# A change to a kernel

A Trainium2 kernel in Tile. Each change is traced through the code before it is run; then its result is given, and at the end why.

## The inputs

From the reference program:

~~~python
D_MODEL = 1024
BATCH = 1
SEQ = 2048
DEPTH = 1
CHUNK = 64
Q_BLOCK = 128
MEM_LEN = 256
FOX_HEAD_DIM = 64
FOX_WIDTH = 3 * D_MODEL // 8
FOX_HEADS = FOX_WIDTH // FOX_HEAD_DIM
MLSTM_HEADS = 4
MLSTM_WIDTH = 3 * D_MODEL // 8
MLSTM_HEAD_DIM = MLSTM_WIDTH // MLSTM_HEADS
MEM_HEADS = 4
MEM_WIDTH = D_MODEL // 4
MEM_HEAD_DIM = MEM_WIDTH // MEM_HEADS
MIX_WIDTH = FOX_WIDTH + MLSTM_WIDTH + MEM_WIDTH
CONV_WIDTH = 4
LN_EPS = 1e-5
DEEPNORM_ALPHA = (2.0 * DEPTH) ** 0.25
DEEPNORM_BETA = (8.0 * DEPTH) ** -0.25
IN_SPLITS = (FOX_WIDTH, FOX_WIDTH, FOX_WIDTH, FOX_HEADS, FOX_WIDTH,
             MLSTM_WIDTH, MLSTM_WIDTH, MLSTM_WIDTH, MLSTM_HEADS, MLSTM_HEADS, MLSTM_WIDTH, MLSTM_WIDTH,
             MEM_WIDTH, MEM_WIDTH)
IN_COLS = sum(IN_SPLITS)
kernel_name = "fox_mlstm_memory_hybrid_deepnorm"
_first_inputs = setup_inputs
~~~

The reference program's inputs, by name, type and shape:

~~~text
x: float32 [1, 2048, 1024]
mem: float32 [1, 256, 1024]
w_in: float32 [1, 1024, 3982]
fox_f_bias: float32 [1, 6]
mlstm_conv_w: float32 [1, 4, 768]
mlstm_conv_b: float32 [1, 768]
mlstm_i_bias: float32 [1, 4]
mlstm_f_bias: float32 [1, 4]
mlstm_norm_g: float32 [1, 384]
w_mem_kv: float32 [1, 1024, 512]
w_out: float32 [1, 1024, 1024]
ln_g: float32 [1, 1024]
ln_b: float32 [1, 1024]
~~~

## The kernel

This version passes the check below.

~~~python
import math
from contextlib import ExitStack
import numpy as np
import concourse.bass as bass
import concourse.tile as tile
from concourse import mybir
from concourse.masks import make_identity
from concourse._compat import with_exitstack
F32 = mybir.dt.float32
F32R = mybir.dt.float32r
BF16 = mybir.dt.bfloat16
AF = mybir.ActivationFunctionType
ALU = mybir.AluOpType
AX = mybir.AxisListType
PSUM = bass.MemoryType.PSUM
DRAM = bass.MemoryType.DRAM
P = 128
D = 1024
T = 2048
KT = D // P
BLK = 512
NBLK = T // BLK
FH, FD = 6, 64
LH, LD = 4, 96
LW = LH * LD
MH = 4
NMEM = 256
EPS = 1e-5
ALPHA = 2.0 ** 0.25
NEG = -1e30
KAPPA_INV = 4.0 * math.sqrt(LD)
O_FQ, O_FK, O_FV, O_FF, O_FZ = 0, 384, 768, 1152, 1158
O_MQ, O_MK, O_MV, O_MI, O_MF, O_MO, O_MZ = 1542, 1926, 2310, 2694, 2698, 2702, 3086
O_RQ, O_RZ = 3470, 3726
def _cols():
    r = lambda a, n: list(range(a, a + n))
    groups = [r(O_FF, 6) + r(O_MF, 4) + r(O_MI, 4) + r(O_RZ, 256)]
    groups += [r(O_RQ, 128), r(O_RQ + 128, 128)]
    groups += [r(O_MQ + 128 * j, 128) for j in range(3)]
    groups += [r(O_MK + 128 * j, 128) for j in range(3)]
    rows = r(O_MV, LW) + r(O_MO, LW) + r(O_MZ, LW)
    groups += [rows[288 * j:288 * (j + 1)] for j in range(4)]
    for p in range(FH // 2):
        for h in (2 * p, 2 * p + 1):
            groups.append(r(O_FQ + 64 * h, 64) + r(O_FK + 64 * h, 64))
        groups.append(r(O_FV + 128 * p, 128) + r(O_FZ + 128 * p, 128))
    return groups
GROUPS = _cols()
G_GATE, G_RQ, G_LQK, G_LROW, G_FOX = 0, 1, 3, 9, 13
MGROUPS = [list(range(0, 128)), list(range(128, 256)), list(range(256, 512))]
def _offsets(groups):
    off, o = [], 0
    for g in groups:
        off.append(o)
        o += KT * len(g)
    return off, o
W_OFF, W_TOT = _offsets(GROUPS)
M_OFF, M_TOT = _offsets(MGROUPS)
@with_exitstack
def kernel_body(ctx: ExitStack, tc: tile.TileContext, xt, x, wg, memt, wm, wo, cw, gb, ng, lg, lb, out):
    nc = tc.nc
    PE, ACT, DVE, POOL, SP = nc.tensor, nc.scalar, nc.vector, nc.gpsimd, nc.sync
    def pool(name, bufs, space=None):
        kw = {"space": space} if space is not None else {}
        return ctx.enter_context(tc.tile_pool(name=name, bufs=bufs, **kw))
    cp = pool("const", 1)
    sp = pool("sb", 2)
    pp = pool("ps", 1, PSUM)
    dp = pool("dram", 1, DRAM)
    BUFS = dict(x=16, raw=3, w=5, kb=5, qb=3, v=8, p=2, ph=2, pl=3, acc=2, ot=1, zs=4, tz=2, y=2,
                ta=6, cst=2, st=2, mx=2, pj=2, o=1, ms=1, sm=3, gs=6)
    n = [0]
    def sb(shape, dt, tag, name=None):
        n[0] += 1
        return sp.tile(shape, dt, tag=tag, name=f"{name or tag}_{n[0]}", bufs=BUFS[tag])
    def ps(tag):
        n[0] += 1
        return pp.tile([P, 512], F32, tag=tag, name=f"{tag}_{n[0]}", bufs=BUFS[tag])
    def const(shape, dt, name):
        return cp.tile(shape, dt, tag=name, name=name)
    def dram(shape, dt, name):
        return dp.tile(shape, dt, tag=name, name=name)
    mm = PE.matmul
    def dma(out, in_):
        fix = lambda a: a.bitcast(F32) if a.dtype == F32R else a
        SP.dma_start(out=fix(out), in_=fix(in_))
    ident = const([P, P], F32, "ident")
    make_identity(nc, ident)
    ident_r = const([P, P], F32R, "ident_r")
    DVE.tensor_copy(ident_r, ident)
    ident_b = const([P, P], BF16, "ident_b")
    DVE.tensor_copy(ident_b, ident)
    stack2 = const([P, 64], F32, "stack2")
    DVE.tensor_tensor(stack2, ident[:, 0:64], ident[:, 64:128], op=ALU.add)
    twos = const([P, 1], F32, "twos")
    POOL.memset(twos, 2.0)
    mrow_b = const([P, P], BF16, "mrow_b")
    POOL.memset(mrow_b, 0.0)
    POOL.affine_select(mrow_b, mrow_b, pattern=[[-1, P]], compare_op=ALU.is_ge, fill=NEG, base=0,
                       channel_multiplier=1)
    mcol_b = const([P, 2, P], BF16, "mcol_b")
    POOL.memset(mcol_b[:, 0, :], NEG)
    POOL.memset(mcol_b[:, 1, :], 0.0)
    POOL.affine_select(mcol_b[:, 1, :], mcol_b[:, 1, :], pattern=[[1, P]], compare_op=ALU.is_ge, fill=NEG,
                       base=0, channel_multiplier=-1)
    ones_c = const([FH, 1], F32, "ones_c")
    POOL.memset(ones_c, 1.0)
    mhalf = const([P, LH], F32, "mhalf")
    POOL.memset(mhalf, -0.5)
    gb_sb = const([P, 14], F32, "gb_sb")
    dma(out=gb_sb, in_=gb.partition_broadcast(P))
    ng_sb = const([P, LW], F32, "ng_sb")
    cw_sb = const([P, 6, 5], F32, "cw_sb")
    zero_r = const([2, NMEM], F32R, "zero_r")
    POOL.memset(zero_r.bitcast(F32), 0.0)
    tail = const([P, 6, 3], F32, "tail")
    POOL.memset(tail, 0.0)
    cc = const([FH, 1], F32, "ccarry")
    POOL.memset(cc, 0.0)
    mcar = const([LH, 1], F32, "mcarry")
    POOL.memset(mcar, 0.0)
    NKM, NQM = 5, 3
    KMB = [const([P, BLK], F32R, f"km{i}") for i in range(NKM)]
    QMB = [const([P, BLK], F32R, f"qm{i}") for i in range(NQM)]
    for t_ in KMB + QMB:
        POOL.memset(t_.bitcast(F32)[64:68, :], 1.0)
    rot = {"k": 0, "q": 0}
    def km_next():
        rot["k"] += 1
        return KMB[(rot["k"] - 1) % NKM]
    def qm_next():
        rot["q"] += 1
        return QMB[(rot["q"] - 1) % NQM]
    qk_scr = [dram([2 * LW, BLK], F32, f"qk_scr{b}") for b in range(NBLK)]
    row_scr = [dram([P, LH * 97 + 2 * LW], F32, f"row_scr{t}") for t in range(T // P)]
    c_scr = [dram([FH, 2, BLK], F32, f"c_scr{b}") for b in range(NBLK)]
    m_scr = [dram([LH, BLK], F32, f"m_scr{b}") for b in range(NBLK)]
    d_scr = [dram([LH, 4], F32, f"d_scr{b}") for b in range(NBLK)]
    y_scr = [dram([BLK, D], F32, f"y_scr{b}") for b in range(NBLK)]
    km_scr = {}
    kb_scr = {}
    v_scr = {}
    def split(raw, dst_hi, dst_lo):
        ACT.copy(dst_hi, raw)
        DVE.tensor_tensor(dst_lo, raw, dst_hi.bitcast(F32), op=ALU.subtract)
    def load_w(src, off, ncol):
        hi, lo = [], []
        nk = 8 if ncol == 128 else 4
        for k0 in range(0, KT, nk):
            raw = sb([P, 1152], F32, "raw")
            dma(out=raw[:, 0:nk * ncol], in_=src[:, off + k0 * ncol:off + (k0 + nk) * ncol])
            h = sb([P, 1152], F32R, "w", "wh")
            l = sb([P, 1152], F32R, "w", "wl")
            split(raw[:, 0:nk * ncol], h[:, 0:nk * ncol], l[:, 0:nk * ncol])
            hi.append(h)
            lo.append(l)
        def acc(part, k):
            t_ = (hi if part == 0 else lo)[k // nk]
            return t_[:, (k % nk) * ncol:(k % nk + 1) * ncol]
        return acc
    xs = {}
    def load_x(b):
        hi, lo = [], []
        for k0 in range(0, KT, 2):
            raw = sb([P, 1152], F32, "raw")
            dma(out=raw[:, 0:1024], in_=xt[b, :, k0 * BLK:(k0 + 2) * BLK])
            h = sb([P, 1024], F32R, "x", "xh")
            l = sb([P, 1024], F32R, "x", "xl")
            split(raw[:, 0:1024], h, l)
            hi.append(h)
            lo.append(l)
        xs[b] = lambda part, k: (hi if part == 0 else lo)[k // 2][:, (k % 2) * BLK:(k % 2 + 1) * BLK]
    PASSES = ((0, 0), (0, 1), (1, 0))
    def proj_cols(w, xa, nfree=BLK):
        t_ = ps("pj")
        for k in range(KT):
            for i, (a, b) in enumerate(PASSES):
                mm(t_[:, 0:nfree], w(a, k), xa(b, k), start=(k == 0 and i == 0), stop=(k == KT - 1 and i == 2))
        return t_
    def proj_rows(w, xa, c0, dst):
        for k in range(KT):
            for i, (a, b) in enumerate(PASSES):
                mm(dst, xa(a, k)[:, c0:c0 + P], w(b, k), start=(k == 0 and i == 0), stop=(k == KT - 1 and i == 2))
    def make_q(src):
        qm, qb = qm_next(), sb([P, BLK], F32R, "qb")
        ACT.activation(qm[0:64, :], src, AF.Copy, scale=0.125)
        DVE.scalar_tensor_tensor(qb[64:128, :], src, 0.125, qm[0:64, :].bitcast(F32), op0=ALU.mult,
                                 op1=ALU.subtract)
        dma(out=qb[0:64, :], in_=qm[0:64, :])
        return qm, qb
    def make_k(src, nk, lo_part):
        km, kb = km_next(), sb([P, BLK], F32R, "kb")
        ACT.copy(kb[64:128, 0:nk], src)
        if lo_part:
            ACT.copy(km[0:64, 0:nk], src)
            DVE.tensor_tensor(kb[0:64, 0:nk], src, km[0:64, 0:nk].bitcast(F32), op=ALU.subtract)
        else:
            DVE.tensor_tensor(kb[0:64, 0:nk], src, kb[64:128, 0:nk].bitcast(F32), op=ALU.subtract)
            dma(out=km[0:64, 0:nk], in_=kb[64:128, 0:nk])
        return km, kb
    def att_max(it):
        qm, ks, diag = it["qm"], it["ks"], it["diag"]
        npc = len(ks)
        m4 = sb([P, 4], F32, "sm", "m4")
        if not diag:
            km = ks[0][0]
            for s2 in range(2):
                t_ = ps("mx")
                for s in range(2):
                    mm(t_[:, s * 256:(s + 1) * 256], qm[0:64, (2 * s2 + s) * P:(2 * s2 + s + 1) * P],
                       km[0:64, 0:NMEM], start=True, stop=True)
                DVE.tensor_reduce(m4[:, 2 * s2:2 * s2 + 2], t_.rearrange("p (s k) -> p s k", s=2), axis=AX.X,
                                  op=ALU.max)
        else:
            mp = sb([P, 4, NBLK], F32, "sm", "mp")
            for s in range(4):
                for i, (km, kb, nk) in enumerate(ks):
                    dg = i == npc - 1
                    t_ = ps("mx")
                    ncol = (s + 1) * P if dg else BLK
                    w_ = max(256, ncol)
                    mm(t_[:, 0:w_], qm[0:66, s * P:(s + 1) * P], km[0:66, 0:w_], start=True, stop=not dg)
                    if dg:
                        mm(t_[:, s * P:(s + 1) * P], ident_b, mrow_b, start=False, stop=True)
                    DVE.reduce_max(mp[:, s, i:i + 1], t_[:, 0:ncol], axis=AX.X)
            if npc > 1:
                DVE.reduce_max(m4, mp[:, :, 0:npc], axis=AX.X)
            else:
                m4 = mp[:, :, 0]
        r8 = sb([P, 2, 4], F32R, "sm", "r8")
        DVE.tensor_scalar(r8[:, 0, :], m4, -1.0, None, op0=ALU.mult)
        DVE.scalar_tensor_tensor(r8[:, 1, :], m4, -1.0, r8[:, 0, :].bitcast(F32), op0=ALU.mult, op1=ALU.subtract)
        t_ = ps("ms")
        PE.transpose(t_.bitcast(F32R)[0:8, 0:P], r8.rearrange("p a b -> p (a b)"), ident_r)
        rr = sb([8, P], F32R, "sm", "rr")
        DVE.tensor_copy(rr, t_[0:8, 0:P])
        for i in range(2):
            dma(out=qm[66 + i:67 + i, :], in_=rr[4 * i:4 * i + 4, :])
    def att_sum(it):
        qm, qb, ks, diag, vget = it["qm"], it["qb"], it["ks"], it["diag"], it["v"]
        o = ps("o")
        chunks = []
        for i in reversed(range(len(ks))):
            km, kb, nk = ks[i]
            dg = diag and i == len(ks) - 1
            for j in range(nk // P):
                chunks.append((km, kb, j, i, min(j * P, 256) if dg else 0, dg))
        hold = diag and len(ks) == 1
        acc = None
        for ci, (km, kb, j, i, q0, dg) in enumerate(chunks):
            nq = BLK - q0
            last = ci == len(chunks) - 1
            st = ps("st")
            kc = slice(j * P, (j + 1) * P)
            mm(st[:, 0:nq], km[0:68, kc], qm[0:68, q0:BLK], start=True, stop=False)
            if dg and j < 3:
                mm(st[:, 0:P], ident_b, mcol_b[:, 1, :], start=False, stop=False)
            elif dg:
                mm(st[:, 0:256], ident_b, mcol_b.rearrange("p a b -> p (a b)"), start=False, stop=False)
            mm(st[:, 0:nq], kb[:, kc], qb[:, q0:BLK], start=False, stop=True)
            p_ = sb([P, BLK], F32, "acc" if ci == 0 else "p")
            ph = sb([P, BLK], F32R, "ph")
            pl = sb([P, BLK], F32R, "pl")
            ACT.activation(p_[:, 0:nq], st[:, 0:nq], AF.Exp)
            ACT.copy(ph[:, 0:nq], p_[:, 0:nq])
            DVE.tensor_tensor(pl[:, 0:nq], p_[:, 0:nq], ph[:, 0:nq].bitcast(F32), op=ALU.subtract)
            v_ = vget(i, j)
            mm(o[:, q0:BLK], v_, ph[:, 0:nq], start=(ci == 0), stop=False)
            if hold and ci == 0:
                held = (v_, pl)
            else:
                mm(o[:, q0:BLK], v_, pl[:, 0:nq], start=False, stop=last and not hold)
            if ci == 0:
                acc = p_
            else:
                POOL.tensor_tensor(acc[:, q0:BLK], acc[:, q0:BLK], p_[:, 0:nq], op=ALU.add)
        if hold:
            mm(o, held[0], held[1], start=False, stop=True)
        ot = sb([P, BLK], F32, "ot")
        ACT.copy(ot, o)
        t_ = ps("ms")
        for s in range(4):
            mm(t_[:, s * 64:(s + 1) * 64], ot[:, s * P:(s + 1) * P], stack2, start=True, stop=True)
        for s in range(4):
            mm(t_[:, 256 + s:257 + s], acc[:, s * P:(s + 1) * P], twos, start=True, stop=True)
        rec = sb([P, 4], F32, "sm", "rec")
        DVE.reciprocal(rec, t_[:, 256:260])
        yt = it["y"]
        DVE.tensor_tensor(yt, t_[:, 0:256].rearrange("p (s d) -> p s d", s=4),
                          rec.unsqueeze(2).broadcast_to([P, 4, 64]), op=ALU.mult)
        DVE.tensor_tensor(yt, yt, it["zs"], op=ALU.mult)
    def put_y(b, col, ytile, w_):
        dma(out=y_scr[b][:, col:col + w_].rearrange("(s p) c -> p s c", p=P), in_=ytile)
    def gates(hf, g14):
        f10 = g14[:, :, 0:10]
        def small(name):
            return sb([P, 8, 10], F32, "gs", name)
        nx, ax, e, z2, h_ = (small(s) for s in ("nx", "ax", "e", "z2", "hh"))
        z = ax
        DVE.tensor_scalar(nx, f10, 0.0, None, op0=ALU.min)
        DVE.scalar_tensor_tensor(ax, f10, -1.0, f10, op0=ALU.mult, op1=ALU.max)
        ACT.activation(e, ax, AF.Exp, scale=-1.0)
        DVE.tensor_scalar(z, e, 2.0, None, op0=ALU.add)
        DVE.reciprocal(z2, z)
        DVE.tensor_tensor(z, e, z2, op=ALU.mult)
        DVE.tensor_tensor(z2, z, z, op=ALU.mult)
        DVE.tensor_scalar(h_, z2, 1.0 / 17.0, None, op0=ALU.mult)
        for d_ in (15, 13, 11, 9, 7, 5, 3):
            DVE.scalar_tensor_tensor(h_, h_, 1.0 / d_, z2, op0=ALU.add, op1=ALU.mult)
        DVE.scalar_tensor_tensor(h_, h_, 1.0, z, op0=ALU.add, op1=ALU.mult)
        res = []
        lsps = []
        for bi in range(2):
            lsp = sb([P, 4, 68], F32, "tz", "lsp")
            bs = slice(4 * bi, 4 * bi + 4)
            POOL.memset(lsp, 0.0)
            DVE.scalar_tensor_tensor(lsp[:, :, 0:6], h_[:, bs, 0:6], -2.0, nx[:, bs, 0:6], op0=ALU.mult, op1=ALU.add)
            DVE.scalar_tensor_tensor(lsp[:, :, 32:36], h_[:, bs, 6:10], -2.0, nx[:, bs, 6:10], op0=ALU.mult,
                                     op1=ALU.add)
            DVE.tensor_copy(lsp[:, :, 64:68], g14[:, bs, 10:14])
            lsps.append(lsp)
        for bi in range(2):
            b = 2 * hf + bi
            lsp = lsps[bi]
            t_ = ps("ms")
            for s in range(4):
                PE.transpose(t_[0:68, s * P:(s + 1) * P], lsp[:, s, :], ident)
            crow = sb([FH, BLK], F32, "ta", "crow")
            DVE.tensor_tensor_scan(crow, ones_c.broadcast_to([FH, BLK]), t_[0:6, :], cc, op0=ALU.mult, op1=ALU.add)
            DVE.tensor_copy(cc, crow[:, BLK - 1:BLK])
            nch = sb([FH, BLK], F32R, "ta", "nch")
            ncl = sb([FH, BLK], F32R, "ta", "ncl")
            DVE.tensor_scalar(nch, crow, -1.0, None, op0=ALU.mult)
            DVE.scalar_tensor_tensor(ncl, crow, -1.0, nch.bitcast(F32), op0=ALU.mult, op1=ALU.subtract)
            dma(out=c_scr[b][:, 0, :], in_=nch)
            dma(out=c_scr[b][:, 1, :], in_=ncl)
            v3 = lambda a: a.rearrange("p (c t) -> p c t", t=P)
            ends = lambda a: v3(a)[:, :, P - 1:P]
            bc = lambda a: a.broadcast_to([LH, 4, P])
            qrow = sb([P, BLK], F32, "ta", "qrow")
            POOL.memset(qrow, 0.0)
            lf = sb([LH, BLK], F32, "ta", "lf")
            ACT.copy(lf, t_[32:36, :])
            br = sb([LH, BLK], F32, "ta", "br")
            for s in range(4):
                cs = slice(s * P, (s + 1) * P)
                DVE.tensor_tensor_scan(br[:, cs], ones_c[0:LH].broadcast_to([LH, P]), lf[:, cs], 0.0, op0=ALU.mult,
                                       op1=ALU.add)
            ii = lf
            ACT.copy(ii, t_[64:68, :])
            ar = qrow[0:4, :]
            DVE.tensor_tensor(ar, ii, br, op=ALU.subtract)
            ml = lf
            for s in range(4):
                cs = slice(s * P, (s + 1) * P)
                DVE.tensor_tensor_scan(ml[:, cs], ar[:, cs], ar[:, cs], -3e38, op0=ALU.max, op1=ALU.max)
            mc = sb([LH, 5, 1], F32, "sm", "mc")
            DVE.tensor_copy(mc[:, 0, :], mcar)
            DVE.tensor_tensor_scan(mc[:, 1:5, 0], ends(ml)[:, :, 0], ends(br)[:, :, 0], mc[:, 0, :], op0=ALU.max,
                                   op1=ALU.add)
            DVE.tensor_copy(mcar, mc[:, 4, :])
            mt = ml
            DVE.tensor_tensor(v3(mt), v3(ml), bc(mc[:, 0:4, :]), op=ALU.max)
            DVE.tensor_tensor(v3(qrow[32:36, :]), bc(mc[:, 0:4, :]), v3(mt), op=ALU.subtract)
            DVE.scalar_tensor_tensor(qrow[64:68, :], br, -1.0, mt, op0=ALU.mult, op1=ALU.subtract)
            DVE.tensor_tensor(v3(qrow[96:100, :]), v3(ar), bc(ends(mt)), op=ALU.subtract)
            nm = br
            DVE.tensor_scalar(nm, mt, -1.0, None, op0=ALU.mult)
            dma(out=m_scr[b][:, :], in_=nm)
            de = sb([LH, 4], F32, "sm", "de")
            DVE.tensor_tensor(de, mc[:, 0:4, 0], ends(mt)[:, :, 0], op=ALU.subtract)
            ACT.activation(de, de, AF.Exp)
            dma(out=d_scr[b][:, :], in_=de)
            t2 = ps("ms")
            for s in range(4):
                PE.transpose(t2[:, s * P:(s + 1) * P], qrow[:, s * P:(s + 1) * P], ident)
            t2v = t2.rearrange("p (s q c) -> p s q c", s=4, q=4)
            acol = cp.tile([P, 4, 4], F32, tag=f"acol{b % 2}", name=f"acol{b}")
            exq = cp.tile([P, 4, 3, 4], F32, tag=f"exq{b % 2}", name=f"exq{b}")
            DVE.tensor_copy(acol, t2v[:, :, 0, 0:4])
            ACT.activation(exq, t2v[:, :, 1:4, 0:4], AF.Exp)
            dec = cp.tile([P, LH, 4], F32, tag=f"dec{b % 2}", name=f"dec{b}")
            dma(out=dec.rearrange("p h c -> p (h c)"),
                         in_=d_scr[b].rearrange("h c -> (h c)").unsqueeze(0).broadcast_to([P, LH * 4]))
            res.append((acol, exq, dec))
        return res
    cstate = [None]
    c0 = sb([LD, LH, 97], F32, "cst")
    POOL.memset(c0, 0.0)
    cstate[0] = c0
    def ml_cols(j, b, w):
        t_ = proj_cols(w, xs[b])
        u = sb([P, 516], F32, "ta", "u")
        DVE.tensor_copy(u[:, 0:3], tail[:, j, :])
        ACT.copy(u[:, 3:515], t_)
        DVE.tensor_copy(tail[:, j, :], u[:, 512:515])
        v_ = sb([P, 516], F32, "ta", "cv")
        ACT.activation(v_[:, 0:512], t_, AF.Identity, scale=cw_sb[:, j, 3:4], bias=cw_sb[:, j, 4:5])
        for i in range(3):
            DVE.scalar_tensor_tensor(v_[:, 0:512], u[:, i:i + 512], cw_sb[:, j, i:i + 1], v_[:, 0:512], op0=ALU.mult,
                                     op1=ALU.add)
        ACT.activation(u[:, 0:512], v_[:, 0:512], AF.Tanh, scale=0.5)
        DVE.scalar_tensor_tensor(v_[:, 0:512], u[:, 0:512], 1.0, v_[:, 0:512], op0=ALU.add, op1=ALU.mult)
        dma(out=qk_scr[b][j * P:(j + 1) * P, :], in_=v_[:, 0:512])
    def ml_rows(g, tt, w):
        b, s = tt // 4, tt % 4
        t_ = ps("pj")
        proj_rows(w, xs[b], s * P, t_[:, 0:288])
        lo_, hi_ = 288 * g, 288 * (g + 1)
        stg = sb([P, 292], F32, "tz", "stg")
        a, e = max(lo_, 0), min(hi_, LW)
        if a < e:
            nh = (e - a) // LD
            h0 = a // LD
            vv = stg[:, 0:nh * 97].rearrange("p (h e) -> p h e", e=97)
            POOL.memset(vv[:, :, 96:97], 1.0)
            ACT.copy(vv[:, :, 0:96], t_[:, 0:nh * LD].rearrange("p (h e) -> p h e", e=LD))
            dma(out=row_scr[tt][:, h0 * 97:(h0 + nh) * 97], in_=stg[:, 0:nh * 97])
        a, e = max(lo_, LW), min(hi_, 2 * LW)
        if a < e:
            c = slice(a - lo_, e - lo_)
            o_ = sb([P, 292], F32, "tz", "stg")
            ACT.activation(o_[:, 0:e - a], t_[:, c], AF.Tanh, scale=0.5)
            DVE.tensor_scalar(o_[:, 0:e - a], o_[:, 0:e - a], 0.5, 0.5, op0=ALU.mult, op1=ALU.add)
            dma(out=row_scr[tt][:, 388 + a - LW:388 + e - LW], in_=o_[:, 0:e - a])
        a, e = max(lo_, 2 * LW), min(hi_, 3 * LW)
        if a < e:
            c = slice(a - lo_, e - lo_)
            o_ = sb([P, 292], F32, "tz", "stg")
            ACT.activation(o_[:, 0:e - a], t_[:, c], AF.Tanh, scale=0.5)
            DVE.scalar_tensor_tensor(o_[:, 0:e - a], o_[:, 0:e - a], 1.0, t_[:, c], op0=ALU.add, op1=ALU.mult)
            dma(out=row_scr[tt][:, 772 + a - 2 * LW:772 + e - 2 * LW], in_=o_[:, 0:e - a])
    def ml_chunk(tt, cols):
        b, s = tt // 4, tt % 4
        acol, exq, dec = cols
        qk = sb([LD, 8, P], F32, "raw", "qk")
        dma(out=qk, in_=qk_scr[b][:, s * P:(s + 1) * P].rearrange("(m d) t -> d m t", d=LD))
        rw = sb([P, 1156], F32, "raw", "rows")
        dma(out=rw, in_=row_scr[tt][:, :])
        dd = sb([P, LH, P], F32, "ta", "dd")
        dma(out=dd, in_=m_scr[b][:, s * P:(s + 1) * P].unsqueeze(0).broadcast_to([P, LH, P]))
        vv = rw[:, 0:388].rearrange("p (h e) -> p h e", e=97)
        so = rw[:, 388:772].rearrange("p (h e) -> p h e", e=LD)
        gz = rw[:, 772:1156]
        for h in range(LH):
            ACT.activation(dd[:, h, :], dd[:, h, :], AF.Exp, bias=acol[:, s, h:h + 1])
        POOL.affine_select(dd, dd, pattern=[[0, LH], [1, P]], compare_op=ALU.is_ge, fill=0.0, base=0,
                           channel_multiplier=-1)
        st = ps("st")
        for h in range(LH):
            mm(st[:, h * P:(h + 1) * P], qk[:, 4 + h, :], qk[:, h, :], start=True, stop=True)
        DVE.tensor_tensor(dd, st.rearrange("p (h t) -> p h t", h=LH), dd, op=ALU.mult)
        kt = ps("ms")
        for h in range(LH):
            PE.transpose(kt[:, h * LD:(h + 1) * LD], qk[:, 4 + h, :], ident[0:LD, 0:LD])
        kr = sb([P, LH, LD], F32, "ta", "kr")
        ACT.copy(kr.rearrange("p h d -> p (h d)"), kt[:, 0:LW])
        vw = sb([P, LH, 97], F32, "ta", "vw")
        POOL.tensor_tensor(vw, vv, exq[:, s, 2, :].unsqueeze(2).broadcast_to([P, LH, 97]), op=ALU.mult)
        a1 = ps("mx")
        for h in range(LH):
            mm(a1[:, h * 97:(h + 1) * 97], dd[:, h, :], vv[:, h, :], start=True, stop=True)
        a2 = ps("mx")
        cs = cstate[0]
        for h in range(LH):
            mm(a2[:, h * 97:(h + 1) * 97], qk[:, h, :], cs[:, h, :], start=True, stop=True)
        a3 = ps("ms")
        for h in range(LH):
            mm(a3[0:LD, h * 97:(h + 1) * 97], kr[:, h, :], vw[:, h, :], start=True, stop=True)
        cn = sb([LD, LH, 97], F32, "cst")
        for h in range(LH):
            DVE.scalar_tensor_tensor(cn[:, h, :], cs[:, h, :], dec[0:LD, h, s:s + 1], a3[0:LD, h * 97:(h + 1) * 97],
                                     op0=ALU.mult, op1=ALU.add)
        cstate[0] = cn
        nd = sb([P, LH, 97], F32, "ta", "nd")
        ACT.copy(nd.rearrange("p h e -> p (h e)"), a1[:, 0:388])
        for h in range(LH):
            DVE.scalar_tensor_tensor(nd[:, h, :], a2[:, h * 97:(h + 1) * 97], exq[:, s, 0, h:h + 1], nd[:, h, :],
                                     op0=ALU.mult, op1=ALU.add)
        ab = sb([P, LH, 1], F32, "sm", "ab")
        DVE.scalar_tensor_tensor(ab, nd[:, :, 96:97], -1.0, nd[:, :, 96:97], op0=ALU.mult, op1=ALU.max)
        rc = sb([P, LH, 1], F32, "sm", "rc")
        DVE.scalar_tensor_tensor(ab, exq[:, s, 1, :].unsqueeze(2), KAPPA_INV, ab, op0=ALU.mult, op1=ALU.max)
        DVE.reciprocal(rc, ab)
        st6 = sb([P, LH, 6], F32, "sm", "st6")
        mv = sb([P, LH, 2], F32, "sm", "mv")
        hg = so
        for h in range(LH):
            DVE.scalar_tensor_tensor(hg[:, h, :], nd[:, h, 0:LD], rc[:, h, :], so[:, h, :], op0=ALU.mult, op1=ALU.mult)
            DVE.bn_stats(st6[:, h, :], hg[:, h, :])
        for h in range(LH):
            DVE.bn_aggr(mv[:, h, :], st6[:, h, :])
        rs = sb([P, LH], F32, "sm", "rs")
        DVE.tensor_scalar(rs, mv[:, :, 1], EPS, 4.0, op0=ALU.add, op1=ALU.mult)
        rs2 = sb([P, LH], F32, "sm", "rs2")
        POOL.tensor_tensor(rs2, rs, mhalf, op=ALU.pow)
        POOL.tensor_tensor(gz, gz, ng_sb, op=ALU.mult)
        for h in range(LH):
            DVE.tensor_scalar(hg[:, h, :], hg[:, h, :], mv[:, h, 0:1], rs2[:, h:h + 1], op0=ALU.subtract,
                              op1=ALU.mult)
        yl = sb([P, LW], F32, "y", "yl")
        DVE.tensor_tensor(yl, hg.rearrange("p h e -> p (h e)"), gz, op=ALU.mult)
        dma(out=y_scr[b][s * P:(s + 1) * P, LW:2 * LW], in_=yl)
    def mem_setup():
        mh, ml_ = [], []
        for k0 in range(0, KT, 4):
            mraw = sb([P, 1152], F32, "raw")
            dma(out=mraw[:, 0:1024], in_=memt[:, k0 * NMEM:(k0 + 4) * NMEM])
            h = sb([P, 1024], F32R, "x", "mh")
            l = sb([P, 1024], F32R, "x", "mlo")
            split(mraw[:, 0:1024], h, l)
            mh.append(h)
            ml_.append(l)
        xa = lambda part, k: (mh if part == 0 else ml_)[k // 4][:, (k % 4) * NMEM:(k % 4 + 1) * NMEM]
        res = []
        for g in range(2):
            w = load_w(wm, M_OFF[g], 128)
            t_ = proj_cols(w, xa, NMEM)
            for hh in range(2):
                km, kb = make_k(t_[64 * hh:64 * hh + 64, 0:NMEM], NMEM, hh == 0)
                dma(out=km[64:66, 0:NMEM], in_=zero_r)
                h = 2 * g + hh
                km_scr["m", h] = dram([66, NMEM], F32, f"mkm{h}")
                kb_scr["m", h] = dram([P, NMEM], F32, f"mkb{h}")
                dma(out=km_scr["m", h][:, :], in_=km[0:66, 0:NMEM])
                dma(out=kb_scr["m", h][:, :], in_=kb[:, 0:NMEM])
                res.append((km, kb))
        w = load_w(wm, M_OFF[2], 256)
        t_ = ps("pj")
        for c in range(2):
            proj_rows(w, xa, c * P, t_[:, c * 256:(c + 1) * 256])
        vt = []
        for g in range(2):
            v_ = sb([P, 2, 2, P], F32R, "v")
            src = t_.rearrange("p (c g h d) -> p g c h d", c=2, g=2, h=2)[:, g]
            ACT.copy(v_[:, :, :, 0:64], src)
            DVE.tensor_tensor(v_[:, :, :, 64:128], src, v_[:, :, :, 0:64].bitcast(F32), op=ALU.subtract)
            v_scr["m", g] = dram([P, 512], F32, f"mv{g}")
            dma(out=v_scr["m", g][:, :], in_=v_.rearrange("p a b c -> p (a b c)"))
            vt.append(v_)
        return res, vt
    def mem_reload():
        res, vt = [], []
        for h in range(MH):
            km, kb = km_next(), sb([P, BLK], F32R, "kb")
            dma(out=km[0:66, 0:NMEM], in_=km_scr["m", h][:, :])
            dma(out=kb[:, 0:NMEM], in_=kb_scr["m", h][:, :])
            res.append((km, kb))
        for g in range(2):
            v_ = sb([P, 2, 2, P], F32R, "v")
            dma(out=v_.rearrange("p a b c -> p (a b c)"), in_=v_scr["m", g][:, :])
            vt.append(v_)
        return res, vt
    pend = []
    def push(it):
        att_max(it)
        pend.append(it)
        while len(pend) > 1:
            flush1()
    def flush1():
        it = pend.pop(0)
        att_sum(it)
        if it["done"] is not None:
            it["done"]()
    def flush():
        while pend:
            flush1()
    def gate_rows(src, dst, tz):
        ACT.activation(tz, src, AF.Tanh, scale=0.5)
        DVE.scalar_tensor_tensor(dst, tz, 1.0, src, op0=ALU.add, op1=ALU.mult)
    first = [True]
    def half(hf):
        b0 = 2 * hf
        mk, mvt = mem_setup() if hf == 0 else mem_reload()
        wgate = None
        for b in (b0, b0 + 1):
            load_x(b)
            if wgate is None:
                wgate = load_w(wg, W_OFF[G_GATE], len(GROUPS[G_GATE]))
        if first[0]:
            dma(out=ng_sb, in_=ng.partition_broadcast(P))
            dma(out=cw_sb, in_=cw.rearrange("p (j c) -> p j c", j=6))
            first[0] = False
        g14 = sb([P, 8, 14], F32, "gs", "g14")
        mz = {}
        for bi in range(2):
            for g in range(2):
                mz[bi, g] = sb([P, 4, P], F32, "zs")
            for s in range(4):
                t_ = ps("pj")
                proj_rows(wgate, xs[b0 + bi], s * P, t_[:, 0:270])
                DVE.tensor_tensor(g14[:, 4 * bi + s, :], t_[:, 0:14], gb_sb, op=ALU.add)
                tz = sb([P, 256], F32, "tz")
                ACT.activation(tz, t_[:, 14:270], AF.Tanh, scale=0.5)
                for g in range(2):
                    DVE.scalar_tensor_tensor(mz[bi, g][:, s, :], tz[:, g * P:(g + 1) * P], 1.0,
                                             t_[:, 14 + g * P:14 + (g + 1) * P], op0=ALU.add, op1=ALU.mult)
        cols = gates(hf, g14)
        wq = [load_w(wg, W_OFF[G_RQ + g], 128) for g in range(2)]
        for g in range(2):
            for bi in range(2):
                t_ = proj_cols(wq[g], xs[b0 + bi])
                yt = sb([P, 4, P], F32, "y")
                for hh in range(2):
                    qm, qb = make_q(t_[64 * hh:64 * hh + 64, :])
                    km, kb = mk[2 * g + hh]
                    push(dict(qm=qm, qb=qb, ks=[(km, kb, NMEM)], diag=False,
                              v=lambda i, j, hh=hh, g=g: mvt[g][:, j, hh, :],
                              y=yt[:, :, hh * 64:hh * 64 + 64], zs=mz[bi, g][:, :, hh * 64:hh * 64 + 64],
                              done=(lambda b=b0 + bi, g=g, yt=yt: put_y(b, 768 + 128 * g, yt, 128)) if hh else None))
        for j in range(6):
            w = load_w(wg, W_OFF[G_LQK + j], 128)
            for bi in range(2):
                ml_cols(j, b0 + bi, w)
        flush()
        for g in range(4):
            w = load_w(wg, W_OFF[G_LROW + g], 288)
            for tt in range(8):
                ml_rows(g, 8 * hf + tt, w)
        chunk = [0]
        def next_chunk():
            if chunk[0] < 8:
                ml_chunk(8 * hf + chunk[0], cols[chunk[0] // 4])
                chunk[0] += 1
        for pr in range(FH // 2):
            gi = G_FOX + 3 * pr
            w = load_w(wg, W_OFF[gi + 2], 256)
            vt, zs = [], []
            for bi in range(2):
                z_ = sb([P, 4, P], F32, "zs")
                zs.append(z_)
                for s2 in range(2):
                    t_ = ps("pj")
                    for s in range(2):
                        proj_rows(w, xs[b0 + bi], (2 * s2 + s) * P, t_[:, s * 256:(s + 1) * 256])
                    tv = t_.rearrange("p (s c) -> p s c", s=2)
                    v_ = sb([P, 2, 2, P], F32R, "v")
                    src = tv[:, :, 0:128].rearrange("p s (h d) -> p s h d", h=2)
                    ACT.copy(v_[:, :, :, 0:64], src)
                    DVE.tensor_tensor(v_[:, :, :, 64:128], src, v_[:, :, :, 0:64].bitcast(F32), op=ALU.subtract)
                    vt.append(v_)
                    tz = sb([P, 2, P], F32, "tz")
                    gate_rows(tv[:, :, 128:256], z_[:, 2 * s2:2 * s2 + 2, :], tz)
            if hf == 0:
                for i, v_ in enumerate(vt):
                    v_scr[pr, i] = dram([P, 512], F32, f"v_scr{pr}_{i}")
                    dma(out=v_scr[pr, i][:, :], in_=v_.rearrange("p a b c -> p (a b c)"))
                vall = vt
            else:
                old = []
                for i in range(4):
                    v_ = sb([P, 2, 2, P], F32R, "v")
                    dma(out=v_.rearrange("p a b c -> p (a b c)"), in_=v_scr[pr, i][:, :])
                    old.append(v_)
                vall = old + vt
            ys = {}
            for hh in range(2):
                h = 2 * pr + hh
                w = load_w(wg, W_OFF[gi + hh], 128)
                ks = []
                if hf == 1:
                    flush()
                    for b in range(2):
                        km, kb = km_next(), sb([P, BLK], F32R, "kb")
                        dma(out=km[0:66, :], in_=km_scr[h, b][:, :])
                        dma(out=kb, in_=kb_scr[h, b][:, :])
                        ks.append((km, kb, BLK))
                for bi in range(2):
                    b = b0 + bi
                    t_ = proj_cols(w, xs[b])
                    qm, qb = make_q(t_[0:64, :])
                    km, kb = make_k(t_[64:128, :], BLK, False)
                    dma(out=km[64:66, :], in_=c_scr[b][h])
                    if hf == 0:
                        km_scr[h, b] = dram([66, BLK], F32, f"km_scr{h}_{b}")
                        kb_scr[h, b] = dram([P, BLK], F32, f"kb_scr{h}_{b}")
                        dma(out=km_scr[h, b][:, :], in_=km[0:66, :])
                        dma(out=kb_scr[h, b][:, :], in_=kb)
                    ks = ks + [(km, kb, BLK)]
                    if hh == 0:
                        ys[bi] = sb([P, 4, P], F32, "y")
                    push(dict(qm=qm, qb=qb, ks=list(ks), diag=True,
                              v=lambda i, j, hh=hh, va=vall: va[2 * i + j // 2][:, j % 2, hh, :],
                              y=ys[bi][:, :, hh * 64:hh * 64 + 64], zs=zs[bi][:, :, hh * 64:hh * 64 + 64],
                              done=(lambda b=b, pr=pr, yt=ys[bi]: put_y(b, 128 * pr, yt, 128)) if hh else None))
                next_chunk()
                if h % 3 == 2:
                    next_chunk()
        flush()
        while chunk[0] < 8:
            next_chunk()
    half(0)
    half(1)
    lg_sb = sb([P, 1152], F32, "raw", "lg")[:, 0:D]
    lb_sb = sb([P, 1152], F32, "raw", "lb")[:, 0:D]
    dma(out=lg_sb, in_=lg.partition_broadcast(P))
    dma(out=lb_sb, in_=lb.partition_broadcast(P))
    wh, wl = [], []
    for k in range(KT):
        raw = sb([P, 1152], F32, "w", "wraw")
        dma(out=raw[:, 0:D], in_=wo[:, k * D:(k + 1) * D])
        h = sb([P, 1024], F32R, "x", "woh")
        l = sb([P, 1024], F32R, "x", "wol")
        split(raw[:, 0:D], h, l)
        wh.append(h)
        wl.append(l)
    for tt in range(T // P):
        yr = sb([P, 1152], F32, "w", "yr")
        dma(out=yr[:, 0:D], in_=y_scr[tt // 4][(tt % 4) * P:(tt % 4 + 1) * P, :])
        xr = sb([P, 1152], F32, "w", "xr")
        dma(out=xr[:, 0:D], in_=x[tt * P:(tt + 1) * P, :])
        yh = [sb([P, 4, P], F32R, "ph", "yh") for _ in range(2)]
        yl = [sb([P, 4, P], F32R, "pl", "ylo") for _ in range(2)]
        for g in range(2):
            t_ = ps("st")
            for k in range(4):
                PE.transpose(t_[:, k * P:(k + 1) * P], yr[:, (4 * g + k) * P:(4 * g + k + 1) * P], ident)
            tv = t_.rearrange("p (k t) -> p k t", k=4)
            ACT.copy(yh[g], tv)
            DVE.tensor_tensor(yl[g], tv, yh[g].bitcast(F32), op=ALU.subtract)
        ya = lambda part, k: (yh if part == 0 else yl)[k // 4][:, k % 4, :]
        st = sb([P, 2, 6], F32, "sm", "lst")
        zz = xr[:, 0:D]
        for g in range(2):
            t_ = ps("pj")
            cs = slice(g * 512, (g + 1) * 512)
            for k in range(KT):
                for i, (a, b) in enumerate(PASSES):
                    mm(t_, ya(a, k), (wh if b == 0 else wl)[k][:, cs], start=(k == 0 and i == 0),
                       stop=(k == KT - 1 and i == 2))
            DVE.scalar_tensor_tensor(zz[:, cs], zz[:, cs], ALPHA, t_, op0=ALU.mult, op1=ALU.add)
            DVE.bn_stats(st[:, g, :], zz[:, cs])
        mv = sb([P, 2], F32, "sm", "lmv")
        DVE.bn_aggr(mv, st.rearrange("p a b -> p (a b)"))
        va = sb([P, 1], F32, "sm", "lva")
        DVE.tensor_scalar(va, mv[:, 1:2], EPS, None, op0=ALU.add)
        rs = sb([P, 1], F32, "sm", "lrs")
        POOL.tensor_tensor(rs, va, mhalf[:, 0:1], op=ALU.pow)
        DVE.tensor_scalar(zz, zz, mv[:, 0:1], rs, op0=ALU.subtract, op1=ALU.mult)
        POOL.tensor_tensor(zz, zz, lg_sb, op=ALU.mult)
        POOL.tensor_tensor(zz, zz, lb_sb, op=ALU.add)
        dma(out=out[tt * P:(tt + 1) * P, :], in_=zz)
def _layout(inputs):
    f = lambda n: np.asarray(inputs[n])
    x = f("x")[0]
    a = {}
    a["xt"] = np.ascontiguousarray(x.reshape(NBLK, BLK, KT, P).transpose(0, 3, 2, 1)).reshape(NBLK, P, KT * BLK)
    a["x"] = np.ascontiguousarray(x)
    w = f("w_in")[0].reshape(KT, P, -1)
    a["wg"] = np.concatenate([w[:, :, g].transpose(1, 0, 2).reshape(P, -1) for g in GROUPS], axis=1)
    a["memt"] = np.ascontiguousarray(f("mem")[0].reshape(NMEM, KT, P).transpose(2, 1, 0)).reshape(P, KT * NMEM)
    wm = f("w_mem_kv")[0].reshape(KT, P, -1)
    a["wm"] = np.concatenate([wm[:, :, g].transpose(1, 0, 2).reshape(P, -1) for g in MGROUPS], axis=1)
    a["wo"] = np.ascontiguousarray(f("w_out")[0].reshape(KT, P, D).transpose(1, 0, 2)).reshape(P, KT * D)
    cw = np.concatenate([f("mlstm_conv_w")[0], f("mlstm_conv_b")], axis=0)
    a["cw"] = np.ascontiguousarray(cw.reshape(5, 6, P).transpose(2, 1, 0)).reshape(P, 30)
    a["gb"] = np.concatenate([f("fox_f_bias")[0], f("mlstm_f_bias")[0], f("mlstm_i_bias")[0]])
    a["ng"] = np.ascontiguousarray(f("mlstm_norm_g")[0])
    a["lg"] = np.ascontiguousarray(f("ln_g")[0])
    a["lb"] = np.ascontiguousarray(f("ln_b")[0])
    return a
_INS = ["xt", "x", "wg", "memt", "wm", "wo", "cw", "gb", "ng", "lg", "lb"]
def kernel(**inputs):
    import concourse.bacc as _bacc
    from concourse.bass_utils import run_bass_kernel_spmd as _run
    laid = _layout(inputs)
    nc = _bacc.Bacc("TRN2", target_bir_lowering=False, num_devices=1)
    arrays, args = {}, []
    for name in _INS:
        arr = np.ascontiguousarray(laid[name])
        arrays[f"in_{name}_dram"] = arr
        args.append(nc.dram_tensor(f"in_{name}_dram", arr.shape, mybir.dt.from_np(arr.dtype),
                                   kind="ExternalInput").ap())
    args.append(nc.dram_tensor("out_0_dram", (T, D), F32, kind="ExternalOutput").ap())
    with tile.TileContext(nc) as tc:
        kernel_body(tc, *args)
    r = _run(nc, [arrays], core_ids=[0])
    return r.results[0]["out_0_dram"].reshape(1, T, D)
~~~

## The check

Each version is built for the chip and then run in the instruction-level simulator with its race detector on. The run must end, and the outputs must be finite and agree with the reference within bounds. A version can fail by a data race, a semaphore race, a deadlock, NaN or inf, wrong values, a read of memory that it has not written, or a refusal by the build. The simulator fills memory that was never written with NaN and refuses most reads of bytes that still belong to an earlier tile. Tile gives a tile its slot at its first write; tiles of one tag take their slots in the order in which the code first writes them, while other ready work may be reordered; a deadlock over slots is found when the kernel is built.

## Change 1, to the kernel above

~~~diff
--- before.py
+++ after.py
@@ -568,7 +568,23 @@
     def gate_rows(src, dst, tz):
         ACT.activation(tz, src, AF.Tanh, scale=0.5)
         DVE.scalar_tensor_tensor(dst, tz, 1.0, src, op0=ALU.add, op1=ALU.mult)
-    first = [True]
+    fill = []
+    cols = {}
+    def lcol_group(hf, j):
+        w = load_w(wg, W_OFF[G_LQK + j], 128)
+        for bi in range(2):
+            ml_cols(j, 2 * hf + bi, w)
+    def lrow_group(hf, g):
+        w = load_w(wg, W_OFF[G_LROW + g], 288)
+        for tt in range(8):
+            ml_rows(g, 8 * hf + tt, w)
+    credit = [0.0]
+    def spend(amount):
+        credit[0] += amount
+        while fill and credit[0] >= fill[0][0]:
+            cost, fn = fill.pop(0)
+            credit[0] -= cost
+            fn()
     def half(hf):
         b0 = 2 * hf
         mk, mvt = mem_setup() if hf == 0 else mem_reload()
@@ -577,10 +593,9 @@
             load_x(b)
             if wgate is None:
                 wgate = load_w(wg, W_OFF[G_GATE], len(GROUPS[G_GATE]))
-        if first[0]:
+        if hf == 0:
             dma(out=ng_sb, in_=ng.partition_broadcast(P))
             dma(out=cw_sb, in_=cw.rearrange("p (j c) -> p j c", j=6))
-            first[0] = False
         g14 = sb([P, 8, 14], F32, "gs", "g14")
         mz = {}
         for bi in range(2):
@@ -595,11 +610,14 @@
                 for g in range(2):
                     DVE.scalar_tensor_tensor(mz[bi, g][:, s, :], tz[:, g * P:(g + 1) * P], 1.0,
                                              t_[:, 14 + g * P:14 + (g + 1) * P], op0=ALU.add, op1=ALU.mult)
-        cols = gates(hf, g14)
-        wq = [load_w(wg, W_OFF[G_RQ + g], 128) for g in range(2)]
+        cols[hf] = gates(hf, g14)
+        fill.extend([(FC, lambda j=j: lcol_group(hf, j)) for j in range(6)])
+        fill.extend([(FR, lambda g=g: lrow_group(hf, g)) for g in range(4)])
+        fill.extend([(FM, lambda c=c: ml_chunk(8 * hf + c, cols[hf][c // 4])) for c in range(8)])
         for g in range(2):
+            w = load_w(wg, W_OFF[G_RQ + g], 128)
             for bi in range(2):
-                t_ = proj_cols(wq[g], xs[b0 + bi])
+                t_ = proj_cols(w, xs[b0 + bi])
                 yt = sb([P, 4, P], F32, "y")
                 for hh in range(2):
                     qm, qb = make_q(t_[64 * hh:64 * hh + 64, :])
@@ -608,20 +626,7 @@
                               v=lambda i, j, hh=hh, g=g: mvt[g][:, j, hh, :],
                               y=yt[:, :, hh * 64:hh * 64 + 64], zs=mz[bi, g][:, :, hh * 64:hh * 64 + 64],
                               done=(lambda b=b0 + bi, g=g, yt=yt: put_y(b, 768 + 128 * g, yt, 128)) if hh else None))
-        for j in range(6):
-            w = load_w(wg, W_OFF[G_LQK + j], 128)
-            for bi in range(2):
-                ml_cols(j, b0 + bi, w)
-        flush()
-        for g in range(4):
-            w = load_w(wg, W_OFF[G_LROW + g], 288)
-            for tt in range(8):
-                ml_rows(g, 8 * hf + tt, w)
-        chunk = [0]
-        def next_chunk():
-            if chunk[0] < 8:
-                ml_chunk(8 * hf + chunk[0], cols[chunk[0] // 4])
-                chunk[0] += 1
+            spend(WM)
         for pr in range(FH // 2):
             gi = G_FOX + 3 * pr
             w = load_w(wg, W_OFF[gi + 2], 256)
@@ -683,14 +688,16 @@
                               v=lambda i, j, hh=hh, va=vall: va[2 * i + j // 2][:, j % 2, hh, :],
                               y=ys[bi][:, :, hh * 64:hh * 64 + 64], zs=zs[bi][:, :, hh * 64:hh * 64 + 64],
                               done=(lambda b=b, pr=pr, yt=ys[bi]: put_y(b, 128 * pr, yt, 128)) if hh else None))
-                next_chunk()
-                if h % 3 == 2:
-                    next_chunk()
+                spend(WF[hf])
+        if hf == 0:
+            spend(sum(c for c, f_ in fill[:-8]))
         flush()
-        while chunk[0] < 8:
-            next_chunk()
+    FC, FR, FM = 10.0, 23.0, 4.0
+    WM = 20.0
+    WF = (22.0, 30.0)
     half(0)
     half(1)
+    spend(1e9)
     lg_sb = sb([P, 1152], F32, "raw", "lg")[:, 0:D]
     lb_sb = sb([P, 1152], F32, "raw", "lb")[:, 0:D]
     dma(out=lg_sb, in_=lg.partition_broadcast(P))
~~~

### Trace

1. Hunks in order.
- Hunk 1: `first` goes; `fill`, `cols`, `credit`, `lcol_group`, `lrow_group`, `spend` are added. They call `load_w` (tags raw 3, w 5), `ml_cols`, `ml_rows`, `ml_chunk`.
- Hunk 2: `if first[0]` becomes `if hf == 0` for the loads of `ng_sb`, `cw_sb`.
- Hunk 3: `cols[hf] = gates(...)`; 18 entries are queued per half; `wq[g]` is loaded inside the g loop.
- Hunk 4: the direct mLSTM loops, one `flush()` and `next_chunk` go; `spend(WM)` ends each g trip.
- Hunk 5: `spend(WF[hf])` per head, a closing spend in half 0, the constants, `spend(1e9)`.

2. Names. `FC, FR, FM, WM, WF` are assigned before `half(0)` is called. The lambdas bind `j`, `g`, `c` by default argument and `hf` from their own call of `half`. `ng_sb` and `cw_sb` are written in half 0 ahead of any fill entry. Tile generates the semaphores, so the removed blocks carry no hand-written wait.

3. Credit in half 0, queue 6×10, 4×23, 8×4.
- g=0: 20, runs C0, C1, left 0. g=1: C2, C3, left 0.
- h0: 22, C4, C5, left 2. h1: 24, R0, left 1. h2: 23, R1, left 0. h3: 22 < 23, nothing. h4: 44, R2, left 21. h5: 43, R3, left 20, then chunks 0 to 4, left 0.
- Three entries remain, so `fill[:-8]` is empty and the spend adds 0.
All readers of `xs[0]`, `xs[1]` are traced inside half 0. Chunks 5, 6, 7 (block 1, `cols[0][1]`) are carried into half 1.

4. Credit in half 1, queue m5, m6, m7, then the 18 new entries.
- g=0: 20, m5, m6, m7, left 8. g=1: 28, C0, C1, left 8.
- h0: 38, C2 to C4, left 8. h1: 38, C5, R0, left 5. h2: 35, R1, left 12. h3: 42, R2, left 19. h4: 49, R3, left 26, chunks 8 to 13, left 2. h5: chunks 14, 15.
Chunk order is 0 to 15, so `cstate` advances in sequence. `qk_scr` and `row_scr` are written in trace order before the chunks that read them.

5. Do the carried chunks still find their gate columns? `gates` allocates
`acol = cp.tile([P, 4, 4], F32, tag=f"acol{b % 2}", name=f"acol{b}")`, and likewise `exq` and `dec`, in `cp = pool("const", 1)`: one slot per tag. Block 1 and block 3 share tags `acol1`, `exq1`, `dec1`. The tiles are distinct objects, so chunks 5 to 7 read tile acol1 and not acol3; the values are right if they can be scheduled. Tile acol3 gets the slot only after all readers of acol1 end, and these now include chunks 5 to 7, traced after `gates(1, ...)`. In the passing code `while chunk[0] < 8` ran every reader within the same half; that loop is removed. The question becomes whether chunks 5 to 7 can finish before the first write of acol3.

6. What that first write holds. `DVE.tensor_copy(acol, t2v[:, :, 0, 0:4])` and `ACT.activation(exq, t2v[:, :, 1:4, 0:4], AF.Exp)` read `t2 = ps("ms")`. `BUFS` gives `ms=1`. So t2 of block 3 occupies the single ms slot from its first transpose until both reads end, and both reads need the slots of acol1 and exq1.

7. What chunk 5 needs. It reads `acol[:, s, h:h + 1]` as the Exp bias on `dd`, and `exq[:, s, 2, :]`, `exq[:, s, 0, h:h + 1]`, `exq[:, s, 1, :]`. It allocates `kt = ps("ms")` and `a3 = ps("ms")`. In code order the ms tiles of half 1 run: t_, t2 of block 2; t_, t2 of block 3; the ms tiles of the g=0 attention items, less the `att_sum` tile of the last, still pending item; kt5, a3 of chunk 5; kt6, and so on. Tiles of one tag are first written in code order, so kt5 is written after t2 of block 3, and with one slot only after its release.

8. Can the readers of exq1 end without an ms tile of a chunk? Release of exq1 needs the reads in chunks 5, 6 and 7.
- Chunk 6: `DVE.scalar_tensor_tensor(nd[:, h, :], a2[...], exq[:, s, 0, h:h + 1], ...)` needs a2 of chunk 6.
- a2 is `mm(a2[...], qk[:, h, :], cs[:, h, :], ...)` with `cs = cstate[0]`, the `cn` of chunk 5.
- `cn` of chunk 5 reads `a3[0:LD, ...]`, an ms tile, itself built from `kr`, copied out of kt5.
The cycle: exq3's write waits for the release of exq1; that waits for chunk 6's nd update; that waits for cn5, a3 and kt5; kt5 waits for the ms slot held by t2 of block 3; t2's release waits for exq3's write. No reordering of other ready work breaks it.

9. A shorter loop through tag order gives the same result: `dd` of chunk 5 is tag ta, then `kr`, `vw`, `nd`. `vw5` reads exq1 and is first written after `kr5` in tag order, and `kr5` needs kt5. So chunk 5 alone blocks on the ms slot while holding exq1.

10. Block 2 against block 0: tags `acol0`, `exq0`, `dec0` are read by chunks 0 to 3, all traced at h5 of half 0. Those slots are free when `gates(1)` writes block 2.

11. Earlier places, for a fault met sooner. The removed `flush()`: after g=1, one item stays in `pend`, with QMB buffer `qm` and a memory key buffer. km rotation in half 0: memory heads take KMB0 to 3; fox h0 bi0 takes KMB4; its `push` flushes the pending memory item (head 3, KMB3); bi1 takes KMB0 after that. In half 1 `if hf == 1: flush()` precedes the key reloads. Tag v, 8 slots: 2 mvt plus 4 in half 0 fits; in half 1, pr=0 asks 2+4+4 = 10 with mvt[1] still read by the pending item, whose `att_sum` needs none of the later v tiles, though it is traced after `load_w`. Tag zs, 4 slots: `z_` for bi0 and bi1 take the slots of mz[0,0], mz[1,0], already consumed. Tag y, 2 slots: `yl` in `ml_chunk` at h5 meets ys[0] (put out by the push of bi1) and ys[1] (pending), one slot is free. Tag w, 5 slots: each group's weights are consumed within the group. None of these gives a certain fault in half 0.

12. Space: no new tag and no larger tile, so no sum is needed. No new operand or engine assignment appears.

13. Weighing. The cycle of steps 6 to 9 follows from `ms=1`, the one-slot tags `exq{b % 2}` and the three chunks left over by the credit count of step 3; it holds on every schedule. A deadlock over slots is found at build time, ahead of any run-time fault. The forecast is a deadlock at the gates of block 3.

Verdict before the run: it deadlocks (chance of passing: 4 in 100).

### Result

The version deadlocked.

~~~text
DeadlockException: Deadlock detected!
Tile kb_1483_7798 (needed by I-7800, InstDMACopy from kernel.py::86) is waiting for a slot of tag 'kb' of pool 'sb' (bufs=5); all of that tag's slots are held by kb_1130_6070, kb_1131_6073, kb_1132_6076, kb_1133_6079, kb_1482_7795.
Tile rows_1305_6879 (needed by I-6880, InstDMACopy from kernel.py::86) is waiting for a slot of tag 'raw' of pool 'sb' (bufs=3); all of that tag's slots are held by qk_1285_6794, qk_1304_6877, rows_1286_6796.
Tile acol3_6524 (needed by I-6526, InstTensorCopy from kernel.py::380) is waiting for a slot of tag 'acol1' of pool 'const' (bufs=1); all of that tag's slots are held by acol1_781.
Tile ms_1224_6578 (needed by I-6579, InstMatmult from kernel.py::234) is waiting for a slot of tag 'ms' of pool 'ps' (bufs=1); all of that tag's slots are held by ms_1213_6519.
Tile mx_1249_6676 (needed by I-6677, InstMatmult from kernel.py::210) is waiting for a slot of tag 'mx' of pool 'ps' (bufs=2); all of that tag's slots are held by mx_1228_6589, mx_1229_6593.
Tile dec3_6528 (needed by I-6529, InstDMACopy from kernel.py::86) is waiting for a slot of tag 'dec1' of pool 'const' (bufs=1); all of that tag's slots are held by dec1_785.
If the tiles on a line above must be live at the same time, raise bufs= for their tag or give some of them another tag.
  line 782, in kernel: with tile.TileContext(nc) as tc:
~~~

## Trying a fix

Steps 3 and 5 to 9 found this fault: chunks 5 to 7, left over in `fill`, are traced after `gates(1, ...)`. acol3_6524 waits for acol1_781 and dec3_6528 for dec1_785; ms_1213_6519 holds the only `ms` slot ahead of ms_1224_6578. A repair has to trace the carried chunks after the new projections but before `gates`.

~~~diff
--- before.py
+++ after.py
@@ -611,4 +611,6 @@
                     DVE.scalar_tensor_tensor(mz[bi, g][:, s, :], tz[:, g * P:(g + 1) * P], 1.0,
                                              t_[:, 14 + g * P:14 + (g + 1) * P], op0=ALU.add, op1=ALU.mult)
+        while fill:
+            fill.pop(0)[1]()
         cols[hf] = gates(hf, g14)
         fill.extend([(FC, lambda j=j: lcol_group(hf, j)) for j in range(6)])
~~~

All readers of acol1, exq1 and dec1 now precede the first writes of block 3, and chunk order stays 0 to 15. No space is added. Half 1 starts with credit 0 and 18 entries, and all 16 chunks are done by h4. The remaining risk is tag `v`, where the tenth tile needs mvt[1]; the pending sum that releases it depends on none of the later tiles, so a pass is likely. Chance of passing: 90 in 100.

The patched version passed the check.

The run confirms that draining `fill` ahead of `gates` cures the deadlock; the patched version was not run on a chip. Chunks 5 to 7 still cross into half 1, but give up their pacing by `spend` beside memory attention. The sentence above that begins "A repair has to trace the carried chunks" is too strong: any repair that gives block 3 slots other than block 1's also removes this wait, and for this wait a drain may come before the new projections as well as after them.

## Why change 1 failed

A slot passes on only after the holder's readers end, and one tag's tiles are first written in code order. The first half of the rule shows in the message, the second is in the check's description.

Before the change the `b % 2` tags were safe because `next_chunk()` ran all eight chunks within their own half, so block 1's readers were all traced ahead of block 3's first write.

On a chip. The build stops while the instructions are being ordered, so no program exists and nothing reaches a chip.

The trace in hindsight. Steps 3 and 5 to 7 decided it: three carried chunks, the shared one-slot tags, and `t2` holding ms. The credit counts of steps 3 and 4 recount correctly.

Step 5 is false in "`while chunk[0] < 8` ran every reader". The head loop made 6 + 2 = 8 calls of `next_chunk()`, so that loop ran zero trips.

Steps 8 and 9 closed the cycle through `exq`. The message has no exq line, and the trace did not close the link through `acol`: the Exp on chunk 6's `dd` reads block 1's `acol`, and in tag ta order that `dd` is first written after chunk 5's `kr`, which copies `kt`. Step 11's doubts on tags v, zs, y and the removed `flush()` are settled for the check: the patched version keeps that code and passed.

To carry over. When a change defers work past the first write of a tile that must reuse an old tile's slot, as with `acol{b % 2}`, count which readers of the old tile are now traced after that write. Then check whether anything those readers need waits for that write, through a slot (here ms), the order of a tag or data.
